# A change to a kernel

A Trainium2 kernel in raw Bass. Each change is traced through the code before it is run; then its result is given, and at the end why.

## The inputs

From the reference program:

~~~python
D_MODEL = 1024
BATCH = 1
SEQ = 256
DEPTH = 1
POOL_WINDOWS = (2, 4, 8, 16)
POOL_GROUPS = 4
POOL_GC = 64
POOL_W = POOL_GROUPS * POOL_GC
M_HEADS = 4
M_DH = 64
M_W = M_HEADS * M_DH
M_CONV = 4
M_CHUNK = 128
A_HEADS = 8
A_DH = 64
A_W = A_HEADS * A_DH
MOBA_BLOCK = 256
MOBA_TOPK = 3
Q_BLOCK = 128
MIX_W = POOL_W + M_W + A_W
OFF_MQK = POOL_W
OFF_MV = OFF_MQK + 2 * M_W
OFF_MO = OFF_MV + M_W
OFF_MI = OFF_MO + M_W
OFF_MF = OFF_MI + M_HEADS
OFF_A = OFF_MF + M_HEADS
IN_W = OFF_A + 3 * A_W
D_FF = 2816
FFN_CONV = 3
EPS = 1e-6
DEPTH_2 = 2
N_MIXERS = 3
REL_BUCKETS = 32
REL_EXACT = REL_BUCKETS // 2
REL_MAX_DIST = 128
ATTN_HEADS = 16
HEAD_DIM = D_MODEL // ATTN_HEADS
NSA_KV_HEADS = 4
NSA_QPG = ATTN_HEADS // NSA_KV_HEADS
CMP_STRIDE = 16
CMP_LEN = 2 * CMP_STRIDE
CMP_HIDDEN = 2 * HEAD_DIM
SEL_BLOCK = 64
SEL_COUNT = 16
NSA_WINDOW = 512
NSA_QBLOCK = 64
NSA_IN = ATTN_HEADS * HEAD_DIM + 6 * NSA_KV_HEADS * HEAD_DIM + 3 * ATTN_HEADS
HGRN_HEADS = 8
HGRN_CHUNK = 64
def setup_inputs(seed=0):
    out = dict(first_inputs(seed))
    for name, value in second_inputs(seed + 1).items():
        if name != "x":
            out[name + "_2"] = value
    return out
def setup_inputs(seed=0):
    import zlib
    import numpy as np
    out = dict(_drawn_inputs(seed))
    spreads = {}
    factors = {'ln1_g': 3.637,
     'm_b_i': 64.0,
     'm_norm_g': 8.0,
     'a_q_g': 8.0,
     'a_k_g': 8.0,
     'ln2_g': 4.077,
     'nsa_cmp_pos_2': 3.972,
     'hgrn_norm_gain_2': 25.229,
     'hgrn_lb_2': 3.053}
    for name, (base, spread) in spreads.items():
        noise = np.random.default_rng([zlib.crc32(name.encode()), seed]).standard_normal(out[name].shape)
        drawn = base * np.exp(spread * noise) if base else spread * noise
        out[name] = __import__('jax').numpy.asarray(drawn.astype(out[name].dtype))
    for name, factor in factors.items():
        out[name] = (out[name] * factor).astype(out[name].dtype)
    return out
~~~

## The kernel

This version passes the check below. Parts that the changes do not touch are left out, as marked.

~~~python
import math
from contextlib import ExitStack
import numpy as np
import concourse.bass as bass
from concourse import mybir
F32 = mybir.dt.float32
F32R = mybir.dt.float32r
BF16 = mybir.dt.bfloat16
I32 = mybir.dt.int32
ACT = mybir.ActivationFunctionType
ALU = mybir.AluOpType
AX = mybir.AxisListType.X
P = 128
D = 1024
T = 256
KC = D // P
NT = T // P
D_FF = 2816
FFN_STEPS = D_FF // (2 * P)
M_HEADS = 4
A_HEADS = 8
DH = 64
N_HEADS = 16
N_GROUPS = 4
REL_BUCKETS = 32
REL_EXACT = REL_BUCKETS // 2
REL_MAX_DIST = 128
CMP_STRIDE = 16
CMP_LEN = 32
N_CMP = T // CMP_STRIDE - 1
H_HEADS = 8
LN_EPS = 1e-5
RMS_EPS = 1e-6
MASKED = -1e30
TINY = 1e-19
LARGE = 3e38
V_COLS = DH + N_GROUPS * 2 * DH
ALPHA = (2.0 * 2) ** 0.25
QK_SCALE = DH ** -0.5
POOL_WINDOWS = (2, 4, 8, 16)
PAD = 16
BIAS_COLS = P + T
LEVELS = (64, 32, 16, 8, 4, 2, 1)
# ... lines 44 to 50 stand in the diff
    t = np.arange(T)
    parts = {}
    parts["ident"] = np.eye(P)
    parts["minus_half"] = np.full((P, 1), -0.5)
    parts["one"] = np.ones((P, 1))
    parts["causal"] = np.concatenate([np.zeros((P, P)), np.where(i[None, :] > i[:, None], MASKED, 0.0)], 1)
    parts["late"] = np.concatenate([np.where(i[None, :] < i[:, None], -MASKED, 0.0), np.zeros((P, P))], 1)
    inv = np.zeros((P, 2, T))
    for g, w in enumerate(POOL_WINDOWS):
        inv[64 * (g % 2):64 * (g % 2) + 64, g // 2] = 1.0 / np.minimum(t + 1, w)
    parts["inv_count"] = inv.reshape(P, -1)
    restart = np.ones((P, T))
    restart[:, ::P] = 0.0
    parts["restart"] = restart
    parts["ones"] = np.ones((P, T))
    valid = np.zeros((P, NT, N_CMP))
    for a in range(NT):
        valid[:, a] = (a * P + P - 1 - i)[:, None] >= CMP_STRIDE * np.arange(N_CMP)[None, :] + CMP_LEN - 1
    parts["cmp_valid"] = valid.reshape(P, -1)
    heads = np.zeros((P, 8))
    heads[np.arange(8 * N_CMP), np.arange(8 * N_CMP) // N_CMP] = 1.0
    parts["own_head"] = heads
    parts["levels"] = level_masks()
    at, cols = {}, 0
    for name, a in parts.items():
        at[name] = (cols, a.shape[1])
        cols += a.shape[1]
    return np.concatenate(list(parts.values()), 1).astype(np.float32), at
def level_masks():
    i = np.arange(P)
    levels = []
    for m in LEVELS:
        t = i[i // m % 2 == 1]
        levels.append((i[:, None] // (2 * m) == t[None, :] // (2 * m)) & (i[:, None] // m % 2 == 0))
    return np.concatenate(levels, 1)
def distance_buckets():
    def one_hot(dist):
        n = np.maximum(dist, 0)
        large = REL_EXACT + (np.log(np.maximum(n, 1) / REL_EXACT) / math.log(REL_MAX_DIST / REL_EXACT)
                             * (REL_BUCKETS - REL_EXACT)).astype(np.int64)
        b = np.where(n < REL_EXACT, n, np.minimum(large, REL_BUCKETS - 1))
        return np.eye(REL_BUCKETS)[b].T
    return one_hot(T - 1 - np.arange(BIAS_COLS)).astype(np.float32)
def build_program(nc, io, const_at, out):
    ctx = ExitStack()
    with ctx:
        def sb(name, shape, dt=F32):
            return ctx.enter_context(nc.sbuf_tensor(name, shape, dt))
        def sem(name):
            return ctx.enter_context(nc.semaphore(name))
        n_const = sum(n for _, n in const_at.values())
        consts = sb("consts", [P, n_const])
        raw = sb("raw", [P, RAW_SLOTS, 1024])
        whi = sb("whi", [P, HALF_SLOTS, 1024], F32R)
        wlo = sb("wlo", [P, HALF_SLOTS, 1024], F32R)
        x_tok = sb("x_tok", [P, NT, D])
        xc_at = nc.sbuf_base
        xc = sb("xc", [P, KC, T])
        sq_at = nc.sbuf_base
        sq = sb("sq", [P, KC, T])
        assert sq_at - xc_at == 4 * KC * T
        ahi = sb("ahi", [P, KC, T], F32R)
        alo = sb("alo", [P, KC, T], F32R)
        stats = sb("stats", [P, NT, 2, 6])
        moments = sb("moments", [P, NT, 2])
        spread_sq = sb("spread_sq", [P, NT])
        rstd = sb("rstd", [P, NT])
        table_use = sb("table_use", [P, 1])
        ghi = sb("ghi", [P, 2, T], F32R)
        glo = sb("glo", [P, 2, T], F32R)
        ffn_buf = sb("ffn_buf", [P, 4, 2 * T])
        gate_act, conv_g, conv_u, gated = (ffn_buf[:, n, :].rearrange("p (a b) -> p a b", a=2) for n in range(4))
        zeros = sb("zeros", [P, 512], BF16)
        par = sb("par", [P, 204])
        arena_at = -(-nc.sbuf_base // 32) * 32
        arena = sb("arena", [P, ARENA])
        scratch = nc.dram_tensor("bias_rows", (N_HEADS, 384), F32, kind="Internal").ap()
        ps = ctx.enter_context(nc.psum_tensor("ps", [P, 8, 512], F32))
        def const(name, rows=P):
            at, n = const_at[name]
# ... lines 131 to 295 left out
        evac_done = sem("evac_done")
# ... lines 297 to 404 left out
        def raw_wait(act, h, more=None):
            slot, count = landed[h]
            act.wait_ge(raw_landed[slot], 16 * count if more is None else more * 16 + 16 * count)
        def w_slots(at, count=1):
            hi, lo, at = (whi, wlo, at) if at < HALF_SLOTS else (ehi, elo, at - HALF_SLOTS)
            if count == 1:
                return hi[:, at, :], lo[:, at, :]
            return hi[:, at:at + count, :], lo[:, at:at + count, :]
# ... lines 413 to 657 left out
        def pe_down_step(pe, h, count, first=False):
            for x in range(2):
                pe.wait_ge(lo_ready, count(h + x + 1))
# ... lines 661 to 741 left out
        def act_ffn(act, n, p):
# ... lines 743 to 750 left out
            def turned(tiles, count):
                cols = slice(tiles[0] * P, (tiles[-1] + 1) * P)
                act.wait_ge(g_turned, count)
# ... lines 754 to 774 left out
            act.wait_ge(gu_done, firsts + FFN_STEPS)
            act.activation(gate_act[:, 0, :], ps[:, 0, 0:256], ACT.Silu).then_inc(silu_ready, 1)
            turned((0,), turns + LAST + 1)
            act_split(act, b)
            act_split(act, b + 1)
            act.wait_ge(half_done, body(n, LAST) + 4)
            act.activation(gate_act[:, 1, :], ps[:, 1, 0:256], ACT.Silu).then_inc(silu_ready, 1)
            turned((1,), turns + LAST + 2)
            act_split(act, b + 2)
            act_split(act, b + 3)
            if p < 7:
                for h in range(2):
                    act_turned(act, p + 1, 0, h)
                act_split(act, b + 4)
                act_split(act, b + 5)
                for h in range(2):
                    act_turned(act, p + 1, 1, h)
        def dve_ffn(dve, n, p):
            f = ffn_index(n)
            turns, silus = (FFN_STEPS + 1) * f, silu_count(n)
            def product(a, count):
                dve.wait_ge(silu_ready, count)
                dve.tensor_tensor(gated[:, a, :], gate_act[:, a, :], ps[:, a, 256:512], ALU.mult).then_inc(gated_ready, 1)
            def turned(tiles, count):
                cols = slice(tiles[0] * P, (tiles[-1] + 1) * P)
                dve.wait_ge(g_hi, count)
                dve.tensor_tensor(glo[:, :, cols], ps[:, 3, :].rearrange("p (x t) -> p x t", x=2)[:, :, cols],
                                  ghi[:, :, cols].bitcast(F32), ALU.subtract).then_inc(g_ready, 1)
            product(0, silus + 1)
            product(1, silus + 2)
            for s in range(2, 6):
                dve_split(dve, body(n, 1) + s)
            with dve.Fori(1, LAST) as j:
                turned((0, 1), j + turns)
                for s in (0, 1):
                    dve_split_next(dve, n, j, s)
                for a in range(NT):
                    product(a, j * 2 + (silus + a + 1))
                for s in (2, 3, 4, 5):
                    dve_split_next(dve, n, j, s)
            b = half0[n + 1]
            dve_split(dve, b - 2)
            dve_split(dve, b - 1)
            turned((0, 1), turns + LAST)
            product(0, silus + 2 * LAST + 1)
            turned((0,), turns + LAST + 1)
            dve_split(dve, b)
            dve_split(dve, b + 1)
            for h in range(2):
                dve_z(dve, p + 1, 0, h)
            dve_stats(dve, p + 1, 0)
            product(1, silus + 2 * LAST + 2)
            dve_apply(dve, p + 1, 0)
            turned((1,), turns + LAST + 2)
            dve_split(dve, b + 2)
            dve_split(dve, b + 3)
            if p < 7:
                for h in range(2):
                    dve_turned(dve, p + 1, 0, h)
            for h in range(2):
                dve_z(dve, p + 1, 1, h)
            dve_stats(dve, p + 1, 1)
            dve_apply(dve, p + 1, 1)
            if p < 7:
                for h in range(2):
                    dve_turned(dve, p + 1, 1, h)
                dve_split(dve, b + 4)
                dve_split(dve, b + 5)
        def pe_conv(pe):
            n, p = 2, 1
            def gate_up(h, m, count, steps_done):
                for kh in range(2):
                    pe.wait_ge(lo_ready, count(h + 2 * m + kh + 1))
                    if kh == 0 and steps_done is not None:
                        pe.wait_ge((convg_ready, convu_ready)[m], steps_done)
                    wh, wl = w_slots(w_halves[h + 2 * m + kh][3])
                    for x in range(2):
                        for k in range(4):
                            at = slice(k * 256 + x * P, k * 256 + (x + 1) * P)
                            last = three_pass(pe, ps[:, m, x * T:(x + 1) * T], wh[:, at], wl[:, at],
# ... lines 855 to 862 stand in the diff
            def step(by_halves, steps_done, first):
                h = body(n, 1)
                for m in range(2):
                    gate_up(h, m, by_halves, steps_done)
                pe.wait_ge(conv_g_ready, steps_done)
                pe_down_step(pe, h + 4, by_halves, first)
            step(lambda v: v, 1, True)
            with pe.Fori(1, LAST) as j:
                step(lambda v: j * 6 + v, j + 1, False)
            h = half0[n + 1] - 2
            pe.wait_ge(lo_ready, h + 2)
            pe.wait_ge(conv_g_ready, FFN_STEPS)
            for a in range(NT):
                for m in range(2):
                    for x in range(2):
                        last = pe_down(pe, h + x, x, a, m, last=x == 1)
                    if a == 1 and m == 1:
                        last.then_inc(half_done, 2)
                    else:
                        last.then_inc(y_done, 1)
                    if a == 1:
                        pe_turn(pe, p + 1, 0, m)
        def act_conv(act):
            n, p = 2, 1
            def first_tap(m, halves_done, row):
                conv = (conv_g, conv_u)[m]
                act.wait_ge(half_done, halves_done)
                for x in range(2):
                    last = act.activation(conv[:, x, :], ps[:, m, x * T:(x + 1) * T], ACT.Copy,
                                          scale=row(FCONV + 88 + 22 * m + x))
                last.then_inc(conv0_ready, 1)
            def silu(steps_done):
                act.wait_ge(convg_ready, steps_done)
                act.activation(gate_act, conv_g, ACT.Silu).then_inc(silu_ready, 1)
            def high(steps_done, down_done):
                act.wait_ge(gated_conv_ready, steps_done)
                act.wait_ge(half_done, down_done)
                act.activation(ghi[:, :, :], gated, ACT.Copy).then_inc(conv_hi_ready, 1)
            act_table(act, ACT.Silu)
            h = half0[n]
            def row(c):
                return par[:, c:c + 1]
            first_tap(0, h + 2, row)
            silu(1)
            first_tap(1, h + 4, row)
            for s in range(2, 6):
                act_split(act, body(n, 1) + s)
            with act.Fori(1, LAST) as j:
                def row_j(c):
                    return par[:, bass.ds(j * 2 + c, 1)]
                high(j, j * 6 + (body(n, 1) - 6))
                for s in (0, 1):
                    act_split_next(act, n, j, s)
                first_tap(0, j * 6 + (body(n, 1) - 6 + 2), row_j)
                silu(j + 1)
                for s in (2, 3):
                    act_split_next(act, n, j, s)
                first_tap(1, j * 6 + (body(n, 1) - 6 + 4), row_j)
                for s in (4, 5):
                    act_split_next(act, n, j, s)
            b = half0[n + 1]
            act_split(act, b - 2)
            act_split(act, b - 1)
            def last_row(c):
                return par[:, c + 2 * LAST:c + 2 * LAST + 1]
            high(LAST, body(n, LAST))
            first_tap(0, body(n, LAST) + 2, last_row)
            silu(FFN_STEPS)
            act_split(act, b)
            act_split(act, b + 1)
            first_tap(1, body(n, LAST) + 4, last_row)
            act_split(act, b + 2)
            act_split(act, b + 3)
            high(FFN_STEPS, body(n, LAST) + 6)
            for a in range(NT):
                for h in range(2):
                    act_turned(act, p + 1, a, h)
                if a == 0:
                    act_split(act, b + 4)
                    act_split(act, b + 5)
        def dve_conv(dve):
            n, p = 2, 1
            def taps(m, first_tap_done, links_done, row):
                conv = (conv_g, conv_u)[m]
                dve.wait_ge(conv0_ready, first_tap_done)
                for back in (1, 2):
                    for x in range(2):
                        last = dve.scalar_tensor_tensor(conv[:, x, back:T], ps[:, m, x * T:(x + 1) * T - back],
                                                        row(FCONV + 44 * (2 - back) + 22 * m + x),
                                                        conv[:, x, back:T], ALU.mult, ALU.add)
                    if back == 1:
                        last.then_inc(ffn_chain, 1)
                        dve.wait_ge(ffn_chain, links_done)
                    else:
                        last.then_inc((convg_ready, convu_ready)[m], 1)
            def product(steps_done):
                dve.wait_ge(silu_ready, steps_done)
                dve.wait_ge(convu_ready, steps_done)
                dve.tensor_tensor(gated, gate_act, conv_u, ALU.mult).then_inc(gated_conv_ready, 1)
            def low(steps_done):
                dve.wait_ge(conv_hi_ready, steps_done)
                dve.tensor_tensor(glo[:, :, :], gated, ghi[:, :, :].bitcast(F32), ALU.subtract).then_inc(conv_g_ready, 1)
            def row(c):
                return par[:, c:c + 1]
            taps(0, 1, 1, row)
            taps(1, 2, 2, row)
            product(1)
            for s in range(2, 6):
                dve_split(dve, body(n, 1) + s)
            with dve.Fori(1, LAST) as j:
                def row_j(c):
                    return par[:, bass.ds(j * 2 + c, 1)]
                low(j)
                for s in (0, 1):
                    dve_split_next(dve, n, j, s)
                taps(0, j * 2 + 1, j * 2 + 1, row_j)
                for s in (2, 3):
                    dve_split_next(dve, n, j, s)
                taps(1, j * 2 + 2, j * 2 + 2, row_j)
                product(j + 1)
                for s in (4, 5):
                    dve_split_next(dve, n, j, s)
            b = half0[n + 1]
            dve_split(dve, b - 2)
            dve_split(dve, b - 1)
            def last_row(c):
                return par[:, c + 2 * LAST:c + 2 * LAST + 1]
            low(LAST)
            taps(0, 2 * LAST + 1, 2 * LAST + 1, last_row)
            dve_split(dve, b)
            dve_split(dve, b + 1)
            taps(1, 2 * LAST + 2, 2 * LAST + 2, last_row)
            product(FFN_STEPS)
            dve_split(dve, b + 2)
            dve_split(dve, b + 3)
            low(FFN_STEPS)
            for a in range(NT):
                for h in range(2):
                    dve_z(dve, p + 1, a, h)
                for h in range(2):
                    dve_turned(dve, p + 1, a, h)
            dve_split(dve, b + 4)
            dve_split(dve, b + 5)
        gates_done = sem("gates_done")
        nsa_gates_done = sem("nsa_gates_done")
        rows_done = sem("rows_done")
# ... lines 1009 to 1017 stand in the diff
        def pe_start(pe):
            pe.wait_ge(zeros_ready, 1)
            pe_keep_clock(pe, 30)
            pe.wait_ge(ident_landed, 16)
            for a in range(NT):
                for h in range(2):
                    pe_turn(pe, 0, a, h)
        def pe_params(pe):
            pe.wait_ge(rows_landed, 16 * (len(row_sources) - N_POOL_ROWS + 4))
            pe.wait_ge(pool_rows_landed, 16 * N_POOL_ROWS)
            for g in range(2):
                last = pe.transpose(ps[:, 6, g * P:g * P + n_rows[g]], rows[0:n_rows[g], g, :],
                                    ident[0:n_rows[g], 0:n_rows[g]])
            last.then_inc(par_turned, 1)
        def pe_bias_rows(pe):
            pe.wait_ge(small_landed, 16 * N_SMALL_DMAS)
            pe.matmul(ps[0:N_HEADS, 7, 0:BIAS_COLS], table, hot, start=True, stop=True).then_inc(rows_done, 1)
        def act_start(act):
            act.wait_ge(par_turned, 1)
            at = 0
            for g in range(2):
                last = act.activation(par[:, at:at + n_rows[g]], ps[:, 6, g * P:g * P + n_rows[g]], ACT.Copy)
                at += n_rows[g]
            link(act, act_chain, "act", last)
            act.activation(par[:, AQ:AQ + 1], par[:, AQ:AQ + 1], ACT.Copy, scale=QK_SCALE).then_inc(par_ready, 1)
            act.wait_ge(par_ready, 1)
        def act_bias_rows(act):
            act.wait_ge(rows_done, 1)
            act.activation(bias_row[:, 0:T], ps[0:N_HEADS, 7, 0:T], ACT.Copy).then_inc(rows_evac, 1)
        def dve_start(dve):
            dve.memset(zeros[:, :], 0.0).then_inc(zeros_ready, 1)
            for a in range(NT):
                dve.wait_ge(x_landed[a], 16)
                dve_stats(dve, 0, a)
            for a in range(NT):
                dve_apply(dve, 0, a)
        scores_done = sem("scores_done")
        max_ready = sem("max_ready")
        exp_done = sem("exp_done")
        probT_done = sem("probT_done")
        rsum_ready = sem("rsum_ready")
        scaled_ready = sem("scaled_ready")
        probT_zeros = sem("probT_zeros")
        pe_zeros = {0: 2, A_HEADS: 4}
        probT_hi_ready = sem("probT_hi_ready")
        probT_ready = sem("probT_ready")
        heads_done = sem("heads_done")
        def pe_attention(pe, u0, n, q, k, v, dst, opens, buf, between={}):
            prob = buf[1]
            def product(dst, w, a, first=True, last=True):
                return three_pass(pe, dst, w[0], w[1], a[0], a[1], first, last)
            def scores(i):
                u = u0 + i
                if u >= 2:
                    pe.wait_ge(max_ready, u - 1)
                for t in range(NT):
                    last = product(ps[:, u % 2, t * T:(t + 1) * T], q(i, t), k(i))
                last.then_inc(scores_done, 1)
            def turn(i):
                u = u0 + i
                pe.wait_ge(scaled_ready, u + 1)
                if u >= 2:
                    pe.wait_ge(probT_ready, u - 1)
                for m, block in enumerate((2, 0, 1)):
                    last = pe.transpose(ps[:, 2 + u % 2, m * P:(m + 1) * P], prob[:, u % 3, block * P:(block + 1) * P],
                                        ident)
                last.then_inc(probT_done, 1)
            def values(i):
                u = u0 + i
                pe.wait_ge(probT_ready, u + 1)
                for t in range(NT):
                    blocks = [x[:, u % 2, (1 - t) * T:(2 - t) * T] for x in (probT_hi, probT_lo)]
                    last = product(dst(i), v(i, t), blocks, first=t == 0 and opens(i), last=t == 1)
                last.then_inc(heads_done, 1)
            for i in range(n + 3):
                if i < n:
                    scores(i)
                if i in between:
                    between[i](pe)
                if 2 <= i < n + 2:
# ... lines 1098 to 1185 left out
        qk_hi_ready = sem("qk_hi_ready")
        qk_ready = sem("qk_ready")
# ... lines 1188 to 1204 left out
                if o + a >= 4:
                    pe.wait_ge(evac_done, ev + o + a - 3)
                last, = pe_slab_tokens(pe, base + o, [a], [ps[:, (o + a) % 4, 0:T]])
                if a == 0:
                    last.then_inc(token_tile, 1)
                else:
                    last.then_inc(half_done, 2)
        def pe_tile_channels(pe, base, ev, o):
            if o >= 4:
                pe.wait_ge(evac_done, ev + o - 3)
            pe_half_channels(pe, base + o, ps[:, o % 4, 0:T])
        def pe_unit_channels(pe, h, ev, u):
            if u >= 4:
                pe.wait_ge(evac_done, ev + u - 3)
            pe_half_channels(pe, h, ps[:, u % 4, 0:T])
        def pe_unit_tokens(pe, h, ev, u, a, norm=None, between=None):
            if u >= 4:
                pe.wait_ge(evac_done, ev + u - 3)
            for kh in range(2):
                if a == 0:
                    pe.wait_ge(lo_ready, h + 2 * kh + 2)
                if norm is not None:
                    pe.wait_ge(a_ready, tile_half(norm, a, kh))
                if between is not None and kh == 1:
                    between(pe)
                last = pe_pair(pe, h + 2 * kh, kh, a, ps[:, u % 4, :], kh == 0, kh == 1)
                if a == 1:
                    last.then_inc(half_done, 2)
                elif kh == 1:
                    last.then_inc(token_tile, 1)
        def pe_first_pair(pe, h, ev, norm):
            pe_unit_tokens(pe, h, ev, 0, 0, norm)
            for half in range(2):
                pe_turn(pe, norm, 1, half)
            pe_unit_tokens(pe, h, ev, 1, 1, norm)
        def pe_first(pe):
            for o in range(0, 22, 2):
                if o == 2:
                    pe_bias_rows(pe)
                if o == 4:
                    pe.wait_ge(gate_lo_ready, 1)
                    for k in range(KC):
                        last = three_pass(pe, ps[0:32 + M_HEADS, 5, 0:T], gate_hi[:, k, :], gate_lo[:, k, :],
                                          ahi[:, k, :], alo[:, k, :], k == 0, k == KC - 1)
                    last.then_inc(gates_done, 1)
                if o == 12:
                    pe.wait_ge(mt_ready, 1)
                    pe.wait_ge(emt_ready, 1)
                    for m, row in enumerate((u_g, e_mt)):
                        for a in range(NT):
                            last = pe.transpose(ps[:, 6, 8 * m + 4 * a:8 * m + 4 * a + 4], row[:, a * P:(a + 1) * P],
                                                ident[0:M_HEADS, 0:M_HEADS])
                    last.then_inc(ucols_turned, 1)
                if o == 14:
                    pe.wait_ge(ucols_read, 1)
                    for h in range(M_HEADS):
                        last = pe.matmul(ps[:, 7 - h // 2, (h % 2) * T:(h % 2 + 1) * T],
                                         ident[0:M_HEADS, h:h + 1].to_broadcast([M_HEADS, P]), m_cum,
                                         start=True, stop=True)
                    last.then_inc(mcum_spread, 1)
                if o in (16, 18):
                    m = (o - 16) // 2
                    pe.wait_ge(qk_normed, 1)
                    if m:
                        pe.wait_ge(decay_arg, 1)
                    for c in range(4):
                        for a in range(NT):
                            last = pe.transpose(ps[:, 4 + 2 * m + c // 2, (c % 2) * T + a * P:(c % 2) * T + (a + 1) * P],
                                                z_qk[:, a, (4 * m + c) * P:(4 * m + c + 1) * P], ident)
                    last.then_inc(qk_turned, 1)
                if o == 0:
                    pe_keep_clock(pe, KEEP)
                    pe.wait_ge(lo_ready, half0[0] + 2)
                    first, last = pe_slab_tokens(pe, half0[0], range(NT), [ps[:, a, 0:T] for a in range(NT)],
                                                 lambda k: wait_activations(pe, 0, k))
                    first.then_inc(token_tile, 1)
                    last.then_inc(half_done, 2)
                elif 8 <= o < 12 or o == 16:
                    pe_tile_channels(pe, half0[0], EV_A, o)
                    pe_tile_channels(pe, half0[0], EV_A, o + 1)
# ... lines 1285 to 1296 stand in the diff
                last = pe.matmul(ps[:, 4, c * T:(c + 1) * T], pool_w[:, c, :], p_d[:, c, :], start=True, stop=True)
            last.then_inc(pool_done, 1)
            def numerators(pe):
                pe.wait_ge(ones_ready, 1)
                pe.wait_ge(decay_arg, 1)
                for h in range(M_HEADS):
                    pe.wait_ge(mw_ready, h + 1)
                    col = slice(h * (DH + 1), (h + 1) * (DH + 1))
                    pe.matmul(ps[:, 6, col], decay[:, h, 0:P], m_v[:, 0, h, :], start=True, stop=True)
                    pe.matmul(ps[:, 7, col], decay[:, h, P:T], m_v[:, 0, h, :], start=True, stop=False)
                    last = pe.matmul(ps[:, 7, col], decay[:, h, T:T + P], m_v[:, 1, h, :], start=False, stop=True)
                last.then_inc(num_done, 1)
            def outputs_free(pe):
                pe.wait_ge(po_ready, 1)
            def head_rows(i):
                return slice(DH * (i % 2), DH * (i % 2) + DH)
            pe.wait_ge(mw_ready, M_HEADS)
            pe_attention(pe, 0, A_HEADS,
                         lambda i, t: [x[head_rows(i), i // 2, t * P:(t + 1) * P] for x in (qk_hi, qk_lo)],
                         lambda i: [x[head_rows(i), 4 + i // 2, :] for x in (qk_hi, qk_lo)],
                         lambda i, t: [x[:, t, i // 2, DH * (i % 2):DH * (i % 2) + 2 * DH] for x in (av_hi, av_lo)],
                         lambda i: bank2(4 + i // 4)[:, i // 2 % 2, :], lambda i: i % 2 == 0, a_bufs,
                         {1: numerators, 2: outputs_free})
            pe.wait_ge(hm_ready, 1)
            for c in range(2):
                for a in range(NT):
                    last = pe.transpose(ps[:, 6, c * T + a * P:c * T + (a + 1) * P], h_out[:, a, c * P:(c + 1) * P], ident)
            last.then_inc(mix_turned, 1)
        def act_mix(act, count, src, cs, turned):
            act.wait_ge(mix_turned, turned)
            act.activation(ahi[:, cs:cs + 2, :], src, ACT.Copy).then_inc(mix_hi, 1)
        def dve_mix(dve, count, src, cs):
            dve.wait_ge(mix_hi, count)
            dve.tensor_tensor(alo[:, cs:cs + 2, :], src, ahi[:, cs:cs + 2, :].bitcast(F32), ALU.subtract).then_inc(mix_lo, 1)
        def head_cols(v, o):
            n = 2 * (o // 2 - 6)
            return v[:, o % 2, n:n + 2, :].rearrange("p n (b d) -> p n b d", d=DH)[:, :, 0:3:2, :]
        def act_first(act):
            for o in range(22):
                slab, x = o // 2, o % 2
                channels = slab in (4, 5, 8)
                src = ps[:, o % 4, 0:T]
                if channels or x == 1:
                    act.wait_ge(half_done, half0[0] + o + 1)
                else:
                    act.wait_ge(token_tile, TT_A + {0: 1, 1: 2, 2: 3, 3: 4, 6: 5, 7: 6, 9: 7, 10: 8}[slab])
                if slab < 4:
                    act.activation(z_qk[:, x, 256 * slab:256 * slab + 256], src, ACT.Copy).then_inc(evac_done, 1)
                elif slab < 6:
                    if o == 8:
                        act.wait_ge(pads_ready, 2)
                    act.activation(conv_in[:, o - 8, 3:3 + T], src, ACT.Copy).then_inc(evac_done, 1)
                elif slab < 8:
                    act.activation(head_cols(av_hi, o), src.rearrange("p (n b d) -> p n b d", n=2, b=2),
                                   ACT.Copy).then_inc(av_hi_ready, 1)
                elif slab == 8:
                    if x == 0:
                        act.wait_ge(evac_done, EV_A + 16)
                        act.wait_ge(pads_ready, 3)
                    act.activation(p_in[:, x, PAD:PAD + T], src, ACT.Copy).then_inc(evac_done, 1)
                elif slab == 9:
                    act.activation(m_v[:, x, :, 0:DH], src.rearrange("p (h d) -> p h d", h=M_HEADS),
                                   ACT.Copy).then_inc(evac_done, 1)
                else:
                    act.activation(m_o[:, x, :], src, ACT.Sigmoid).then_inc(evac_done, 1)
                act_split(act, half0[0] + o + HALF_SLOTS)
                if o == 0:
                    act.wait_ge(small_landed, 16 * N_SMALL_DMAS)
                    act.wait_ge(gate_zeros, 1)
                    for m in range(2):
                        act.activation(gate_hi[:, :, 32 * m:32 * m + M_HEADS], gate_w[:, :, M_HEADS * m:M_HEADS * (m + 1)],
                                       ACT.Copy)
                    act.activation(gate2_hi[:, :, :], gate_w2[:, :, :], ACT.Copy).then_inc(gate_hi_ready, 1)
                if o == 2:
                    act_bias_rows(act)
                if o == 6:
                    act.wait_ge(fabs_ready, 1)
                    link(act, act_chain, "act", act.activation(f_abs, f_abs, ACT.Exp, scale=-1.0))
                    act.activation(f_abs, f_abs, ACT.Ln, bias=1.0).then_inc(softplus_ready, 1)
                if o == 8:
                    act.wait_ge(mt_ready, 1)
                    act.activation(e_mt, m_t, ACT.Exp, scale=-1.0).then_inc(emt_ready, 1)
# ... lines 1379 to 1403 left out
        def dve_first(dve):
            def chain(ins):
                link(dve, dve_chain, "dve", ins)
            for o in range(22):
# ... lines 1408 to 1420 left out
                if o in (17, 19):
                    m = (o - 17) // 2
                    dve.wait_ge(qk_hi_ready, m + 1)
                    dve.scalar_tensor_tensor(qk_lo[:, 4 * m:4 * m + 4, :],
                                             ps[:, 4 + 2 * m:6 + 2 * m, :].rearrange("p a (b c) -> p (a b) c", b=2),
                                             par[:, AQ + m:AQ + m + 1], qk_hi[:, 4 * m:4 * m + 4, :].bitcast(F32),
                                             ALU.mult, ALU.subtract).then_inc(qk_ready, 1)
# ... lines 1428 to 2000 left out
        def act_hgrn(act):
# ... lines 2002 to 2010 left out
            def unit(pair, a, function=ACT.Copy):
# ... lines 2012 to 2015 left out
                bank = (16 + 2 * pair + a) % 4 if pair else a
                act.activation((r_v, r_g)[pair // 2][:, a, cols_of(pair % 2)], ps[:, bank, :], function).then_inc(evac_done, 1)
# ... lines 2018 to 2411 left out
~~~

## The check

Each version is built for the chip and then run in the instruction-level simulator with its race detector on. The run must end, and the outputs must be finite and agree with the reference within bounds. A version can fail by a data race, a semaphore race, a deadlock, NaN or inf, wrong values, a read of memory that it has not written, or a refusal by the build. The simulator fills memory that was never written with NaN and refuses most reads of bytes that still belong to an earlier tile.

## Change 1, to the kernel above

~~~diff
--- before.py
+++ after.py
@@ -44,7 +44,7 @@
 RAW_SLOTS = 6
 HALF_SLOTS = 6
 ARENA = 17088
-KEEP = 8
+KEEP = 3
 EXTRA_SLOTS = 2
 def shape_constants():
     i = np.arange(P)
@@ -855,8 +855,10 @@
                                               ahi[:, 4 * kh + k, :], alo[:, 4 * kh + k, :],
                                               kh == 0 and x == 0 and k == 0, kh == 1 and x == 1 and k == 3)
                     last.then_inc(half_done, 1)
+            pe_keep_clock(pe, 18, 0)
             for half in range(2):
                 pe_turn(pe, p, 1, half)
+            pe_keep_clock(pe, 7, 0)
             wait_activations(pe, p)
             for m in range(2):
                 gate_up(half0[n], m, lambda v: v, None)
@@ -1009,9 +1011,9 @@
         rows_evac = sem("rows_evac")
         rows_stored = sem("rows_stored")
         bias_landed = sem("bias_landed")
-        def pe_keep_clock(pe, count):
+        def pe_keep_clock(pe, count, bank=7):
             for _ in range(count):
-                pe.matmul(ps[:, 7, :], zeros[:, 0:P], zeros[:, :], start=True, stop=True)
+                pe.matmul(ps[:, bank, :], zeros[:, 0:P], zeros[:, :], start=True, stop=True)
         def pe_open_outputs(pe):
             for b in range(4):
                 pe.matmul(ps[:, 4 + b, :], zeros[:, 0:P], zeros[:, :], start=True, stop=False, skip_group_check=True)
@@ -1285,12 +1287,14 @@
                 else:
                     pe_tile_tokens(pe, half0[0], EV_A, o)
             pe.wait_ge(evac_done, EV_A + 22)
+            pe_keep_clock(pe, 15)
             pe.wait_ge(mqk_ready, 1)
             for h in range(M_HEADS):
                 lo = DH * (h % 2)
                 q, k = conv_out[lo:lo + DH, h // 2, :], conv_out[lo:lo + DH, 2 + h // 2, :]
                 pe.matmul(ps[:, h, 0:T], k[:, 0:P], q, start=True, stop=True)
                 pe.matmul(ps[:, h, T:T + P], k[:, P:T], q[:, P:T], start=True, stop=True).then_inc(mqk_done, 1)
+            pe_keep_clock(pe, 10)
             pe.wait_ge(pool_ready, 1)
             pe.wait_ge(qk_ready, 2)
             for c in range(2):
~~~

### Trace

1. The hunks. (a) `KEEP` goes from 8 to 3, so there are fewer zero matmuls into bank 7 at `o == 0`. (b) `pe_conv` gains 18 matmuls into bank 0 before `pe_turn(pe, p, 1, half)` and 7 more after it. (c) `pe_keep_clock` gains `bank=7` as a default. (d) After `pe.wait_ge(evac_done, EV_A + 22)`, 15 matmuls write bank 7. Ten more come after the `mqk_done` matmuls, before `pe.wait_ge(pool_ready, 1)` and `pe.wait_ge(qk_ready, 2)`. No semaphore is added or removed.

2. `KEEP`. The matmuls carry no increment and `pe.wait_ge(lo_ready, half0[0] + 2)` follows them. Bank 7 is next written by `pe_bias_rows` at `o == 2`, on the same engine with `start=True`. Fewer fillers remove no wait. Closed.

3. Operands. `zeros` is BF16 [P, 512], written by `dve.memset(...)`. `pe_start` waits `zeros_ready` before any use. The stationary operand is 128 columns and the output is 512 fp32, exactly one bank. The call `pe_keep_clock(pe, 30)` still gets bank 7. Legal.

4. What does bank 7 hold when the 15 matmuls arrive? The PE writes there in turn:
 - `o == 2`: the bias rows.
 - `o == 14`: `ps[:, 7 - h // 2, ...]` puts heads 0 and 1 in bank 7, with `mcum_spread`.
 - `o == 18`: m = 1, and `ps[:, 4 + 2 * m + c // 2, ...]` gives bank 6 for c = 0, 1 and bank 7 for c = 2, 3, with `qk_turned`.
 
 The `o == 18` write is guarded by `decay_arg`, so the spread values are already consumed. The live content at the new matmuls is the c = 2, 3 part of the transposed second half of `z_qk`.

5. Who reads it? In `dve_first` at o = 19, m = 1. It waits `qk_hi_ready` 2, then `scalar_tensor_tensor` writes `qk_lo[:, 4:8, :]` from `ps[:, 6:8, :]`, and increments `qk_ready` to 2. This reads all of banks 6 and 7. The PE's named acknowledgement is `pe.wait_ge(qk_ready, 2)`, which stands after both new bank 7 groups.

6. Does `evac_done >= EV_A + 22` imply that read? Counting ACT's increments by o:
 - slabs 0 to 3: 8
 - slabs 4 and 5: 4
 - slab 8: 2
 - slab 9: 2
 - slab 10: 2
 
 That makes 18. Slabs 6 and 7 increment `av_hi_ready` instead, so the other four belong to tiles o = 12..15. ACT's `act.wait_ge(evac_done, EV_A + 16)` at o = 16 fits those four being counted by then. Totals 16, then o = 16..21 add six: 22. All six late increments are printed ACT evacuations, none is a DVE instruction at o >= 19. ACT can finish o = 21 while DVE has yet to finish o = 19.

7. Could another wait cover it? For its last tile PE needs the weight halves' `lo_ready`. The split pattern runs `HALF_SLOTS` = 6 ahead (`act_split(act, half0[0] + o + HALF_SLOTS)`), so the half for o = 21 belongs to about o = 15, before DVE's o = 19. For o = 21 the bank reuse wait is about `EV_A + 18`, also earlier. `mqk_ready` is waited only after the 15 matmuls. Lines 1379 to 1403 of `act_first` are left out and could hold an ACT wait on later DVE work; no printed line does.

8. Consequence. With `start=True` and zero operands, each matmul overwrites all 512 columns of bank 7 on 128 partitions. A DVE read still pending would take zeros, and one in progress shares bank and quadrants with a TensorE write. The Trainium skill's PSUM page says such overlap is a collision, not arbitrated, and must be semaphore-guarded by bank. ACT's production of `qk_hi` from the same bank lies in left-out lines; if it is before o = 21 in ACT's queue, it is covered, but DVE's read is not.

9. The ten later matmuls follow `mqk_ready`, whose producer is left out. They still precede `qk_ready` 2, so they share the doubt.

10. `pe_conv`, bank 0. The fillers precede `wait_activations(pe, p)`. The old first write of bank 0 followed it. `pe_first_pair` writes bank 0 before `pe_turn(norm, 1, half)`, but only after `a_ready` for tile 0. Whether tile 0's transposes of norm 1 sit in bank 0 is in left-out lines. Not settled. The output banks 4 to 7 of `pe_open_outputs` are not touched.

11. Weighing. The strongest finding is the 15 matmuls into bank 7, met before anything in `pe_conv`. They are unordered on the printed lines with DVE's read of `ps[:, 6:8, :]`, since `evac_done` counts ACT's last tiles and `qk_ready` 2 is waited later. The race detector should report it before values are compared. The remaining doubt is an unseen ACT wait. The forecast is a data race on PSUM bank 7.

Verdict before the run: it fails with a data race (chance of passing: 27 in 100).

### Result

The version failed with a data race.

~~~text
PsumBankConflict: PSUM bank conflict (core 0): PE WRITE(ps) and the earlier DVE READ(ps) both use PSUM bank 7, partitions 0-31, and nothing orders them: the earlier instruction is DVE instruction #91 and engine PE is only synchronized with DVE instructions through #85.
Prior Instruction I-2552 : DVE TensorScalarPtr wait:S[qk_hi_ready]>=2 out=[dt.float32r@qk_lo_52_set+1024:[[2048, 128], [1, 1024]]] in=[dt.float32@ps_set+3072:[[4096, 128], [1, 1024]], dt.float32@par_set+35:[[204, 128], [1, 1]], dt.float32@qk_hi_51_set+1024:[[2048, 128], [1, 1024]]] op0=AluOpType.mult reverse0=False op1=AluOpType.subtract reverse1=False apply_transpose=False is_tensor_scalar_addr=False is_scalar_tensor_tensor=True is_tensor_tensor_scan=False negate_second_output=False  update:S[qk_ready]++1
Current Instruction I-4782 :  PE Matmult wait:S[evac_done]>=22 out=[dt.float32@ps_set+3584:[[4096, 128], [1, 512]]] in=[dt.bfloat16@zeros_set:[[512, 128], [1, 512]], dt.bfloat16@zeros_set:[[512, 128], [1, 128]]] start_tensor_calc=True stop_tensor_calc=True tile_size=(128, 128) tile_position=(0, 0) 
~~~

## Trying a fix

Steps 5 to 8 found it: I-4782 is the first of the 15 matmuls into bank 7, after `evac_done`>=22; I-2552, DVE #91, is the `qk_lo` read that raises `qk_ready` to 2, while PE is synchronized only through #85. The ten matmuls of step 9 share the slip.

~~~diff
--- before.py
+++ after.py
@@ -1288,5 +1288,5 @@
                     pe_tile_tokens(pe, half0[0], EV_A, o)
             pe.wait_ge(evac_done, EV_A + 22)
-            pe_keep_clock(pe, 15)
+            pe_keep_clock(pe, 15, 0)
             pe.wait_ge(mqk_ready, 1)
             for h in range(M_HEADS):
@@ -1295,7 +1295,7 @@
                 pe.matmul(ps[:, h, 0:T], k[:, 0:P], q, start=True, stop=True)
                 pe.matmul(ps[:, h, T:T + P], k[:, P:T], q[:, P:T], start=True, stop=True).then_inc(mqk_done, 1)
+            pe.wait_ge(qk_ready, 2)
             pe_keep_clock(pe, 10)
             pe.wait_ge(pool_ready, 1)
-            pe.wait_ge(qk_ready, 2)
             for c in range(2):
                 last = pe.matmul(ps[:, 4, c * T:(c + 1) * T], pool_w[:, c, :], p_d[:, c, :], start=True, stop=True)
~~~

At `evac_done` 22 every tile in banks 0 to 3 has been read, so bank 0 is free until the `mqk_done` matmuls, which overwrite it. The ten matmuls now follow `qk_ready` 2, which also covers `qk_hi_ready` 2, and still precede the `pool_ready` wait. No count changes, and only matmuls without increments and the `pool_ready` wait move across the wait. The remaining risk is bank 0 in `pe_conv`, where unread transposes or outputs may stand; the lines that would settle it are left out. Chance of passing: 72 in 100.

The patched version passed the check.

The run confirms that both groups of fillers are now ordered, though neither hunk was tested alone and the patched version was not run on a chip. It cures the fault and keeps all 25 matmuls. The ten no longer overlap the `qk_ready` wait, only the one for `pool_ready`. Bank 0 being free at `evac_done` 22 rests partly on left-out increments for slabs 6 and 7; banks 1 to 3 are other candidates on the same count.

## Why change 1 failed

The deciding rule is in the Trainium skill's PSUM page: two engines on one bank and quadrant need a semaphore between them, whichever addresses they touch. Before the change, the PE wrote nothing to bank 7 between its `evac_done` wait and its `qk_ready` wait, so the later wait protected the read. A run on the chip could go wrong too: overlap raises `PSUM_COLLISION` and spoils the read, and a late read would take zeros.

The trace in hindsight. The forecast was right. Steps 5 to 7 decided it, and they hold: the DVE's read, the six ACT evacuations that end the count, and the late `qk_ready` wait. Recounted: 8 + 4 + 4 = 16 through o = 15, the last four being those inferred for slabs 6 and 7; slabs 8, 9 and 10 add six, which makes 22, and the reuse wait for o = 21 is 20 + 1 - 3 = 18. Step 7's doubt about left-out ACT lines is settled by the message's synchronization point. Steps 4, 6 and 9 partly rested on left-out lines (`decay_arg`, the four increments, `mqk_ready`). Step 10's doubt, the bank 0 fillers in `pe_conv`, concerns lines that the patched version leaves unchanged, and the check accepts them. Whether the ten later matmuls raced before the patch was never shown, since the run stopped at the fifteen; the moved wait orders them in any case.

To carry over. When filler matmuls are added to keep the PE clock up, find the last read or write by every other engine of the bank they overwrite and confirm that a wait which covers that access comes before them; a count finished by ACT's evacuations did not cover the DVE's read here.
